# A change to a kernel

A Trainium2 kernel in raw Bass. Each change is traced through the code before it is run; then its result is given, and at the end why.

## The inputs

From the reference program:

~~~python
D_MODEL = 1024
BATCH = 1
SEQ = 1024
DEPTH = 2
DEC_BATCH = 1
DEC_SEQ = 1024
PAST_LEN = 128
N_MIXERS = 2
HEAD_DIM = 64
N_HEADS_A = 16
DILATIONS = ((128, 1), (512, 4), (2048, 16))
N_DIL = len(DILATIONS)
DIL_BLOCK_Q = 64
N_BUCKETS = 32
T5_MAX_DISTANCE = 1024
N_HEADS_B = 16
GRID_W = 64
NA_KH = 8
NA_KW = 16
NA_COL_BLOCK = 16
NA_KEY_COLS = NA_COL_BLOCK + NA_KW
N_GROUPS = 4
EXPERTS_PER_GROUP = 8
N_EXPERTS = N_GROUPS * EXPERTS_PER_GROUP
TOP_K = 2
D_EXPERT = 512
ALPHA = (2 * DEPTH) ** 0.25
BETA = (8 * DEPTH) ** -0.25
N_A_LAYERS = (DEPTH + 1) // 2
N_B_LAYERS = DEPTH // 2
LN_EPS = 1e-5
NEG_INF = -1e30
kernel_name = "hybrid_dilated_neighbourhood_hmoe_encoder"
_drawn_inputs = setup_inputs
def setup_inputs(seed: int = 0) -> dict:
    key = jax.random.key(seed)
    ks = jax.random.split(key, 17)
    f32 = jnp.float32
    def nrm(k, shape, scale):
        return jax.random.normal(k, shape, f32) * scale
    da = N_HEADS_A * HEAD_DIM
    db = N_HEADS_B * HEAD_DIM
    return {
        "x_prompt": nrm(ks[0], (BATCH, SEQ, D_MODEL), 1.0),
        "x_sample": nrm(ks[1], (DEC_BATCH, DEC_SEQ, D_MODEL), 1.0),
        "t5_table": nrm(ks[2], (N_BUCKETS, N_HEADS_A), 0.5),
        "w_qkv_a": nrm(ks[3], (N_A_LAYERS, D_MODEL, N_DIL * 3 * da), D_MODEL ** -0.5),
        "w_o_a": nrm(ks[4], (N_A_LAYERS, da, D_MODEL), BETA * da ** -0.5),
        "w_qkv_b": nrm(ks[5], (N_B_LAYERS, D_MODEL, 3 * db), D_MODEL ** -0.5),
        "w_o_b": nrm(ks[6], (N_B_LAYERS, db, D_MODEL), BETA * db ** -0.5),
        "rpb_b": nrm(ks[7], (N_B_LAYERS, N_HEADS_B, 2 * NA_KH - 1, 2 * NA_KW - 1), 0.5),
        "ln_g": 1.0 + nrm(ks[8], (DEPTH, 2, D_MODEL), 0.02),
        "ln_b": nrm(ks[9], (DEPTH, 2, D_MODEL), 0.02),
        "w_rg": nrm(ks[10], (DEPTH, D_MODEL, N_GROUPS), D_MODEL ** -0.5),
        "b_rg": nrm(ks[11], (DEPTH, N_GROUPS), 0.01),
        "w_re": nrm(ks[12], (DEPTH, D_MODEL, N_EXPERTS), D_MODEL ** -0.5),
        "b_re": nrm(ks[13], (DEPTH, N_EXPERTS), 0.01),
        "w1": nrm(ks[14], (DEPTH, N_EXPERTS, D_MODEL, D_EXPERT), D_MODEL ** -0.5),
        "w3": nrm(ks[15], (DEPTH, N_EXPERTS, D_MODEL, D_EXPERT), D_MODEL ** -0.5),
        "w2": nrm(ks[16], (DEPTH, N_EXPERTS, D_EXPERT, D_MODEL), BETA * D_EXPERT ** -0.5),
    }
def setup_inputs(seed=0):
    import zlib
    import numpy as np
    out = dict(_drawn_inputs(seed))
    spreads = {}
    factors = {'t5_table': 2.685, 'b_rg': 7.175, 'b_re': 6.652}
    for name, (base, spread) in spreads.items():
        noise = np.random.default_rng([zlib.crc32(name.encode()), seed]).standard_normal(out[name].shape)
        drawn = base * np.exp(spread * noise) if base else spread * noise
        out[name] = __import__('jax').numpy.asarray(drawn.astype(out[name].dtype))
    for name, factor in factors.items():
        out[name] = (out[name] * factor).astype(out[name].dtype)
    return out
~~~

## The kernel

This version passes the check below. Parts that the changes do not touch are left out, as marked.

~~~python
from contextlib import ExitStack, contextmanager
import math
import numpy as np
import concourse.bass as bass
from concourse import mybir
F32 = mybir.dt.float32
F32R = mybir.dt.float32r
BF16 = mybir.dt.bfloat16
I32 = mybir.dt.int32
U32 = mybir.dt.uint32
ALU = mybir.AluOpType
ACT = mybir.ActivationFunctionType
AX = mybir.AxisListType
P = 128
D = 1024
KC = D // P
# ... lines 17 to 21 left out
HALF = 512
HEADS = 16
HD = 64
# ... lines 25 to 50 left out
W13_PIECES = 8
# ... lines 52 to 131 left out
    def sem(name):
        taken.append(nc.alloc_semaphore(f"{tag}_{name}"))
        return taken[-1]
# ... lines 135 to 139 left out
def project_qkv(nc, tag, x, w, ident, classes, qT, kT, v, clear=(), bias=None, late=None):
    with ExitStack() as ctx:
        def sb(name, shape, dt=F32):
            return ctx.enter_context(nc.sbuf_tensor(f"{tag}_{name}", shape, dt))
        sem = ctx.enter_context(phase_semaphores(nc, tag))
        n_g = len(classes)
        PASSES = SEQ // HALF
        KH = KC // 2
        COLS = HALF // 2
        PRODUCTS = 7
# ... lines 150 to 162 left out
        x_hi = sb("x_hi", [P, PRODUCTS, KH, HALF], F32R)
        x_lo = sb("x_lo", [P, PRODUCTS, KH, HALF], F32R)
# ... lines 165 to 171 left out
        ps_x = ctx.enter_context(nc.psum_tensor(f"{tag}_ps_x", [P, 2, KH, P], F32))
# ... lines 173 to 276 left out
        with nc.Block() as block:
            @block.gpsimd
            def _(pool):
# ... lines 280 to 333 left out
                def norm_late_rows():
                    pool.memset(late_power[:], -0.5).then_inc(late_ready, 1)
                    pool.wait_ge(x_turned, TILES_OF_PASS)
# ... lines 337 to 355 left out
                if bias:
                    diagonal_bias()
                    pool.wait_ge(x_turned, TILES_OF_PASS)
# ... lines 359 to 363 left out
                if clear:
                    zeros = x_rows[:, 0, 0, 0:2 * P]
                    pool.wait_ge(x_turned, ALL_TILES)
# ... lines 367 to 375 left out
            def _(sp):
                def load_x(c):
# ... lines 378 to 382 left out
                    if x_before(c) is not None:
                        sp.wait_ge(x_turned, x_before(c) + 1)
# ... lines 385 to 400 left out
                def store_result(n, m, u):
# ... lines 402 to 414 left out
                    def store_parts(part, joined, done):
                        part = part[:, u, :].rearrange("c (r i) -> c r i", r=r)
                        if joined:
                            sp.dma_start(rows[HD:3 * HD], part).then_inc(done, 16)
                        else:
                            sp.dma_start(rows[0:HD], part[0:HD]).then_inc(done, 16)
                            sp.dma_start(rows[3 * HD:4 * HD], part[HD:P]).then_inc(done, 16)
# ... lines 422 to 454 left out
            def _(pe):
                def turn(c):
# ... lines 457 to 463 left out
                    for k in range(KH):
                        done = pe.transpose(ps_x[:, c % 2, k, :], x_place(c)[:, 0, bass.ts(k, P)], ident[:])
                    done.then_inc(x_turned, 1)
                def product(p):
# ... lines 468 to 473 left out
                    for u in range(2):
# ... lines 475 to 482 left out
                        for piece in range(1 if kind < 2 else 2):
                            out = bank if kind < 2 else bank[:, bass.ts(piece, COLS)]
                            for k in range(KH):
                                if kind < 2:
                                    own, all_ = bass.ts(u, P), slice(0, HALF)
                                    parts = ((w_hi[:, slot, k, own], x_hi[:, m, k, all_]),
                                             (w_hi[:, slot, k, own], x_lo[:, m, k, all_]),
                                             (w_lo[:, slot, k, own], x_hi[:, m, k, all_]))
                                else:
                                    toks = bass.ts(2 * u + piece, P)
                                    parts = ((x_hi[:, m, k, toks], w_hi[:, slot, k, :]),
                                             (x_hi[:, m, k, toks], w_lo[:, slot, k, :]),
                                             (x_lo[:, m, k, toks], w_hi[:, slot, k, :]))
# ... lines 496 to 520 left out
            def scale_of(kind):
                return HD ** -0.5 if kind == 0 else 1.0
            @block.scalar
            def _(act):
                def w_high(p):
# ... lines 526 to 536 left out
                    act.activation(w_hi[:, p % W_RING], src, ACT.Copy).then_inc(w_hi_done, 1)
                def x_high(c):
# ... lines 539 to 541 left out
                    act.wait_ge(x_turned, c + 1)
                    act.activation(x_hi[:, m, :, bass.ts(t, P)], ps_x[:, c % 2], ACT.Copy).then_inc(x_hi_done, 1)
                def begin(p, u):
# ... lines 545 to 553 left out
                    for row, col in (((0, 0), (1, 1)), ((1, 0),), ((0, 1),))[m]:
                        act.activation(result(row, col, u), ps_out[:, (2 * p + u) % BANKS, :], ACT.Copy
                                       ).then_inc(begun, 1)
                def late_sum(i):
# ... lines 558 to 562 left out
                    act.activation(late_unused, late_rows[i % LATE_RING], ACT.Copy, accum_out=late_total[:, i % 2]
# ... lines 564 to 571 left out
                def finish(p):
# ... lines 573 to 577 left out
                    for u in range(2):
# ... lines 579 to 588 left out
                        act.activation(in_class_order(r, stage[:, u, :].bitcast(F32R), True),
                                       in_class_order(r, result(seq, side, u), False), ACT.Copy, scale=scale_of(kind)
# ... lines 591 to 616 left out
            def _(dve):
                def w_sum(p):
# ... lines 619 to 627 left out
                    dve.tensor_tensor(w_whole[:], w_raw[:, raw_of(n, first_block)],
                                      w_raw[:, raw_of(n, second)], ALU.add if sign > 0 else ALU.subtract
                                      ).then_inc(w_summed, 1)
                def w_low(p):
# ... lines 632 to 635 left out
                    dve.tensor_tensor(w_lo[:, p % W_RING], whole, w_hi[:, p % W_RING].bitcast(F32), ALU.subtract
                                      ).then_inc(w_lo_done, 1)
                def x_low(c):
                    h, m, t = x_tile(c)
                    dve.wait_ge(x_hi_done, c + 1)
                    dve.tensor_tensor(x_lo[:, m, :, bass.ts(t, P)], ps_x[:, c % 2],
                                      x_hi[:, m, :, bass.ts(t, P)].bitcast(F32), ALU.subtract).then_inc(x_lo_done, 1)
                def add(out, a, b, op):
                    dve.tensor_tensor(out, a, b, op).then_inc(added, 1)
                def gather_parts(p, u):
# ... lines 646 to 650 left out
                    if m in (1, 2):
# ... lines 652 to 655 left out
                        add(result(1, 1, u), result(1, 1, u), result(row, col, u),
                            (ALU.subtract, ALU.add)[m - 1])
                        return
                    dve.wait_ge(out_done, 2 * p + u + 1)
                    if m in (4, 5):
                        if m == 5:
                            dve.wait_ge(added, adds_before(p - 1) + 2 * u + 1)
                        add(result(0, 0, u), result(0, 0, u), bank, (ALU.add, ALU.subtract)[m - 4])
# ... lines 664 to 677 left out
                    dve.sem_inc(completed, 1)
                def low_parts(p):
# ... lines 680 to 685 left out
                    for u in range(2):
# ... lines 687 to 690 left out
                        dve.scalar_tensor_tensor(
                            out=in_class_order(r, stage_lo[:, u, :].bitcast(F32R), True),
                            in0=in_class_order(r, result(row, col, u), False), scalar=scale_of(kind),
                            in1=in_class_order(r, stage[:, u, :], True), op0=ALU.mult, op1=ALU.subtract
# ... lines 695 to 788 left out
V_COLS = 2 * HD + 2
LOW = 2 * (HD + 1)
B_COLS = 3 * KEYS + 2 * KEYS + P
W_PARTS = 4
WK = KC // W_PARTS
def diagonal_tiles():
    every = slice(0, P)
    masked = REL - REACH - HD
    out = [(every, slice(0, REACH), 0, masked), (every, slice(REACH, KEYS), 0, REL),
           (every, slice(KEYS, 2 * KEYS), 0, REL - REACH),
           (every, slice(2 * KEYS, 3 * KEYS - REACH), 0, REL - REACH),
           (every, slice(3 * KEYS - REACH, 3 * KEYS), 0, masked)]
    for u in range(2):
        out.append((every, slice((3 + u) * KEYS, (4 + u) * KEYS), 1, REL - P * u))
    out.append((every, slice(5 * KEYS, 5 * KEYS + P), 2, REL))
# ... lines 804 to 811 left out
class MergeInputs:
    ROWS_OF_TILE = 2 * 25 * V_COLS // 2
    def __init__(self, ctx, nc, tag, n_g, w_o, split):
        self.sem = ctx.enter_context(phase_semaphores(nc, tag))
# ... lines 816 to 818 left out
        if split:
            self.wo_hi = ctx.enter_context(nc.sbuf_tensor(f"{tag}_wo_hi", [P, KC, D], F32R))
            self.wo_lo = ctx.enter_context(nc.sbuf_tensor(f"{tag}_wo_lo", [P, KC, D], F32R))
# ... lines 822 to 825 left out
    def part(self, i):
        return slice(WK * i, WK * i + WK)
# ... lines 828 to 841 left out
def dilated_attention(nc, ident, scratch, merge):
# ... lines 843 to 852 left out
    for t in range(SEQ_TILES):
        r, half = t % 4, t // 4
        jobs.append(dict(g=1, t=t, nk=KEYS, bias=(3 + half) * KEYS, chunk=V0[1] + 2 * r,
                         q=slice(half * HALF + r * P, half * HALF + r * P + P), k=lambda x, r=r: of_class(x, 4, r)))
# ... lines 857 to 861 left out
    with ExitStack() as ctx:
        def sb(name, shape, dt=F32):
            return ctx.enter_context(nc.sbuf_tensor(f"da_{name}", shape, dt))
        sem = ctx.enter_context(phase_semaphores(nc, "da"))
# ... lines 866 to 886 left out
        turned = sem("turned")
# ... lines 888 to 895 left out
        with nc.Block() as block:
# ... lines 897 to 901 left out
            def top_rows(g, head):
                to, of = (slice(HD * high_place(kind, head), HD * high_place(kind, head) + HD) for kind in (1, 0))
                return q_top[to, g, head, :].bitcast(F32R), q_cross[of, g, head, :]
            def v_loads(u):
                hp, s = units[u]
                own, to = bass.ts(hp, P), slice(1, 1 + P)
                v0 = scratch.v[s * N_DIL, :, own].rearrange("(c u p) n -> u p c n", u=2, p=HD)
                out = [(v_two[HD:P, s, 0:SEQ_TILES, to], v0[0]), (v_two[0:HD, s, 1:SEQ_TILES + 1, to], v0[1])]
# ... lines 910 to 963 left out
            def _(pool):
                for i, (pad, value) in enumerate((
                        (k_parts[:, 0, :, 0:REACH], 0.0), (k_parts[:, 0, :, REACH + SEQ:K_PAD], 0.0),
                        (v_two[0:HD, :, 0, :], 0.0), (v_two[HD:P, :, SEQ_TILES, :], 0.0),
# ... lines 968 to 983 left out
            def _(pe):
# ... lines 985 to 1001 left out
                def transposes(j):
# ... lines 1003 to 1007 left out
                    for head in range(2):
                        for c in range(nc_):
                            done = pe.transpose(ps_t[:, j % 2, head * nc_ + c, :],
                                                prob[:, j % 2, head, bass.ts(c, P)], ident[:])
                    done.then_inc(turned, 1)
                def outputs(j):
# ... lines 1014 to 1020 left out
                    for head in range(2):
                        own = slice((HD + 1) * head, (HD + 1) * head + HD + 1)
                        for c in range(nc_):
                            for side in range(2):
                                rows_of = bass.ts(side, HD)
                                done = pe.matmul(ps_o[rows_of, j % 2, own], probT[:, j % 4, head * nc_ + c, rows_of],
                                                 v_two[:, u % 2, job["chunk"] + c, own], start=(c == 0),
                                                 stop=(c == nc_ - 1), tile_position=(0, HD * side))
# ... lines 1029 to 1042 left out
            def _(dve):
                dve.memset(q_top[HD:P, :, 0, :], 0.0).then_inc(q_zeroed, 1)
                dve.memset(q_top[0:HD, :, 1, :], 0.0).then_inc(q_zeroed, 1)
                def add_bias(j):
# ... lines 1047 to 1055 left out
                    dve.sem_inc(stepped, 1)
# ... lines 1057 to 1073 left out
            def _(act):
# ... lines 1075 to 1078 left out
                def exps(j):
                    u, n, job = work[j]
                    for head in range(2):
                        act.wait_ge(biased, 2 * j + head + 1)
                        if head == 0 and j >= 2:
                            act.wait_ge(turned, j - 1)
# ... lines 1085 to 1087 left out
                def copy(j):
                    u, n, job = work[j]
                    act.wait_ge(turned, j + 1)
# ... lines 1091 to 1093 left out
                    act.activation(probT[:, j % 4, 0:m, :], ps_t[:, j % 2, 0:m, :], ACT.Copy
# ... lines 1095 to 1109 left out
def merge_and_norm(nc, tag, inputs, x, gain, shift, w_rg, b_rg, w_re, b_re, ident, logits, scratch):
# ... lines 1111 to 1117 left out
    with ExitStack() as ctx:
        def sb(name, shape, dt=F32):
            return ctx.enter_context(nc.sbuf_tensor(f"{tag}_{name}", shape, dt))
        def ps(name, shape):
            return ctx.enter_context(nc.psum_tensor(f"{tag}_{name}", shape, F32))
        sem = inputs.sem
        if inputs.split:
            wo_hi, wo_lo = inputs.wo_hi, inputs.wo_lo
        else:
            wo_hi = sb("wo_hi", [P, KC, D], F32R)
            wo_lo = sb("wo_lo", [P, KC, D], F32R)
        wr = sb("wr", [P, KC, P])
# ... lines 1130 to 1139 left out
        oT_hi = sb("oT_hi", [P, 2, KC, P], F32R)
        oT_lo = sb("oT_lo", [P, 2, KC, P], F32R)
# ... lines 1142 to 1149 left out
        x1T = sb("x1T", [P, KC, P])
        ps_o = ps("ps_o", [P, 2, 4, P])
        ps_x = ps("ps_x", [P, 2, 4, P])
        ps_h = ps("ps_h", [P, H_BANKS, HALF])
        ps_l = ps("ps_l", [P, P])
# ... lines 1155 to 1174 left out
        def spread(w):
            return by_pair(w).unsqueeze(3).to_broadcast([P, PAIRS, 2, HD])
        with nc.Block() as block:
# ... lines 1178 to 1205 left out
            def _(pe):
                def turn_o(t):
                    pe.wait_ge(merges, t + 1)
                    for h in range(2):
                        if t:
                            pe.wait_ge(o_lo, 2 * (t - 1) + h + 1)
                        for k in range(4):
                            done = pe.transpose(ps_o[:, h, k, :], merged[:, t % 2, bass.ts(4 * h + k, P)], ident[:])
                        done.then_inc(o_turned, 1)
                def project(t, h):
# ... lines 1216 to 1219 left out
                    for k in range(KC):
# ... lines 1221 to 1228 left out
                        for m, (stationary, moving) in enumerate(parts):
                            done = pe.matmul(ps_h[:, bank, :], stationary, moving, start=(k == 0 and m == 0),
                                             stop=(k == KC - 1 and m == 2))
                    done.then_inc(projected, 1)
                def turn_x(t):
                    pe.wait_ge(x1_done, t + 1)
                    for h in range(2):
                        if t:
                            pe.wait_ge(x1T_done, 2 * (t - 1) + h + 1)
                        for k in range(4):
                            done = pe.transpose(ps_x[:, h, k, :], x1[:, t % 2, bass.ts(4 * h + k, P)], ident[:])
                        done.then_inc(x1_turned, 1)
                def route(t):
# ... lines 1242 to 1246 left out
                    for k in range(KC):
                        done = pe.matmul(ps_l[:], x1T[:, k, :], wr[:, k, :], start=(k == 0), stop=(k == KC - 1))
# ... lines 1249 to 1263 left out
            def _(act):
# ... lines 1265 to 1268 left out
                def scale(t):
                    if n_g > 1 and t >= ACT_FROM:
                        act.wait_ge(weighted, t + 1)
                        for g in (0, 2):
                            for head in range(HEADS):
                                rows = heads(t % 2, g)[:, head // 2, head % 2, :]
                                done = act.activation(rows, rows, ACT.Copy, scale=weight[:, g, head:head + 1])
                        done.then_inc(scaled, 1)
                def hi(t):
                    for h in range(2):
# ... lines 1279 to 1281 left out
                        act.activation(oT_hi[:, t % 2, 4 * h:4 * h + 4, :], ps_o[:, h], ACT.Copy).then_inc(o_hi, 1)
                def copy_x(t):
                    for h in range(2):
# ... lines 1285 to 1287 left out
                        act.activation(x1T[:, 4 * h:4 * h + 4, :], ps_x[:, h], ACT.Copy).then_inc(x1T_done, 1)
# ... lines 1289 to 1292 left out
                def split_high(i):
                    if not inputs.split:
                        ks = inputs.part(i)
                        act.wait_ge(w_loaded[i], 16)
                        act.activation(wo_hi[:, ks, :], w_raw[:, ks, :], ACT.Copy).then_inc(wo_hi_done, 1)
# ... lines 1298 to 1324 left out
            def _(pool):
                pool.memset(power[:], -0.5).then_inc(ready, 1)
                pool.memset(wr[:], 0.0).then_inc(padded, 1)
                for n, i in enumerate(BY_POOL if not inputs.split else ()):
                    ks = inputs.part(i)
                    pool.wait_ge(wo_hi_done, n + 1)
                    pool.tensor_tensor(wo_lo[:, ks, :], w_raw[:, ks, :], wo_hi[:, ks, :].bitcast(F32), ALU.subtract
# ... lines 1332 to 1337 left out
            def _(dve):
# ... lines 1339 to 1343 left out
                def weigh_first(t):
# ... lines 1345 to 1357 left out
                    dve.tensor_tensor(by_branch(gap[:]), by_pair(low[:]).unsqueeze(1).to_broadcast([P, n_g, PAIRS, 2]),
                                      stat(u, 0), ALU.subtract).then_inc(gapped, 1)
# ... lines 1360 to 1388 left out
                def lo(t):
                    for h in range(2):
                        dve.wait_ge(o_hi, 2 * t + h + 1)
                        at = (slice(None), t % 2, slice(4 * h, 4 * h + 4))
                        dve.tensor_tensor(oT_lo[at], ps_o[:, h], oT_hi[at].bitcast(F32), ALU.subtract
# ... lines 1394 to 1403 left out
                def measure(t):
# ... lines 1405 to 1409 left out
                    dve.sem_inc(stepped, 1)
# ... lines 1411 to 1414 left out
                def centre(t):
# ... lines 1416 to 1423 left out
                    dve.scalar_tensor_tensor(out=centred[:], in0=res[:], scalar=mean_var[:, u, 0:1], in1=gain_sb[:],
                                             op0=ALU.subtract, op1=ALU.mult).then_inc(gained, 1)
# ... lines 1426 to 1443 left out
                def split_low(i):
                    if not inputs.split:
                        ks = inputs.part(i)
                        dve.wait_ge(wo_hi_done, len(BY_POOL) + i + 1)
                        dve.tensor_tensor(wo_lo[:, ks, :], w_raw[:, ks, :], wo_hi[:, ks, :].bitcast(F32), ALU.subtract
# ... lines 1449 to 1479 left out
class Routing:
    def __init__(self, ctx, nc, tag):
        def sb(name, shape, dt=F32):
            return ctx.enter_context(nc.sbuf_tensor(f"{tag}_{name}", shape, dt))
# ... lines 1484 to 1488 left out
class ExpertWeights:
    def __init__(self, ctx, nc, tag, w1, w3, w2):
        sem = ctx.enter_context(phase_semaphores(nc, f"{tag}_raw"))
        self.w1, self.w3, self.w2 = w1, w3, w2
        self.w13_raw = ctx.enter_context(nc.sbuf_tensor(f"{tag}_w13_raw", [P, 2 * W13_PIECES, D], F32))
        self.w2_raw = ctx.enter_context(nc.sbuf_tensor(f"{tag}_w2_raw", [P, W2_PIECES, D], F32))
        self.w_hi = ctx.enter_context(nc.sbuf_tensor(f"{tag}_w_hi", [P, W13_PIECES, D], F32R))
        self.w13_loaded = [sem(f"w13_loaded{i}") for i in range(W13_PIECES // 2)]
        self.w2_loaded = [sem(f"w2_loaded{i}") for i in range(W2_PIECES // 2)]
    def load_w13(self, eng, e, side, i):
        w = (self.w1, self.w3)[i // 2][bass.ds(e, 1), (i % 2) * HALF:(i % 2 + 1) * HALF, :]
        at = side * W13_PIECES + 2 * i
# ... lines 1501 to 1503 left out
    def split_first(self, act, pieces):
        for p in pieces:
            if p % 2 == 0:
                act.wait_ge(self.w13_loaded[p // 2], 32)
            act.activation(self.w_hi[:, p, :], self.w13_raw[:, p, :], ACT.Copy)
# ... lines 1509 to 1511 left out
def route_tokens(nc, tag, routing, weights, const, scratch):
    with ExitStack() as ctx:
        def sb(name, shape, dt=F32):
            return ctx.enter_context(nc.sbuf_tensor(f"{tag}_{name}", shape, dt))
        sem = ctx.enter_context(phase_semaphores(nc, tag))
# ... lines 1517 to 1546 left out
        change, used, new, count, fetch, ahead, after, pack = (sb(n, [1, B]) for n in (
            "change", "used", "new", "count", "fetch", "ahead", "after", "pack"))
# ... lines 1549 to 1573 left out
        with nc.Block() as block:
            @block.sync
            def _(sp):
                loaded = weights.w13_loaded
                for i in range(len(loaded)):
                    sp.sem_inc(loaded[i], 16)
# ... lines 1580 to 1584 left out
            def _(pe):
# ... lines 1586 to 1592 left out
                for i in range(2):
                    done = pe.matmul(ps_expert[:, i], passed_by[:, i:i + 1], const.ident[:, 0:B], start=True, stop=True)
# ... lines 1595 to 1611 left out
            def _(act):
# ... lines 1613 to 1616 left out
                weights.split_first(act, range(W13_PIECES - 2))
                act.wait_ge(expert_turned, 1)
                act.activation(expert_side[:], ps_expert[:], ACT.Copy).then_inc(expert_copied, 1)
                weights.split_first(act, range(W13_PIECES - 2, W13_PIECES))
                act.wait_ge(blocks_marked, 1)
                for t in range(T):
                    act.activation(token_at[:, t], at_block[:, t], ACT.Copy, scale=token[:, t:t + 1]
                                   ).then_inc(tokens_marked, 1)
            @block.gpsimd
            def _(pool):
# ... lines 1627 to 1638 left out
                link(pool.tensor_tensor(change[:, 1:B], expert_side[:, 0, 1:B], expert_side[:, 0, 0:B - 1], ALU.subtract))
# ... lines 1640 to 1657 left out
                pool.wait_ge(weights.w13_loaded[W13_PIECES // 2 - 1], 32)
# ... lines 1659 to 1661 left out
            def _(dve):
# ... lines 1663 to 1678 left out
                dve.tensor_tensor(g_shift[:], g_log, wide(o["g_max"], G), ALU.subtract).then_inc(shifted, 1)
# ... lines 1680 to 1688 left out
                dve.tensor_tensor(o["gap"], o["max2"], o["max1"], ALU.subtract).then_inc(shifted, 1)
# ... lines 1690 to 1703 left out
                tt(starts[:], ends[:], n_rows[:], ALU.subtract)
# ... lines 1705 to 1730 left out
                link(dve.tensor_scalar(o["both"], o["gap_exp"], 1.0, None, ALU.add))
# ... lines 1732 to 1735 left out
                tt(gates_lo[:], gates[:], gates_hi[:].bitcast(F32), ALU.subtract)
# ... lines 1737 to 1757 left out
def closing_programs(sem, space, gain, shift, out, scratch, tiles):
# ... lines 1759 to 1807 left out
    def close_gpsimd(pool):
        pool.sem_inc(rested, 1)
# ... lines 1810 to 1825 left out
    def close_scalar(act):
        def add_up(t):
# ... lines 1828 to 1832 left out
            act.activation(unused[:, 0], rows[:, t % RING], ACT.Copy, accum_out=total[:, t % 2]).then_inc(summed, 1)
# ... lines 1834 to 1885 left out
def experts(nc, tag, routing, weights, ident, scratch, gain, shift, out, tiles):
    with ExitStack() as ctx:
        def sb(name, shape, dt=F32):
            return ctx.enter_context(nc.sbuf_tensor(f"{tag}_{name}", shape, dt))
        def ps(name, shape):
            return ctx.enter_context(nc.psum_tensor(f"{tag}_{name}", shape, F32))
        sem = ctx.enter_context(phase_semaphores(nc, tag))
        FC = D_EXPERT // P
        CHUNK = 11
        W13_LOADS = W13_PIECES // 2
        DVE_LOWS = 6
        POOL_LOWS = W13_PIECES - DVE_LOWS
        W2_LOADS = W2_PIECES // 2
        w13_raw, w2_raw = weights.w13_raw, weights.w2_raw
        w_hi = weights.w_hi
        w2_high = sb("w2_high", [P, W2_PIECES, D], F32R)
        w_lo = sb("w_lo", [P, EXPERT_PIECES, D], F32R)
        x_row = sb("x_row", [P, D])
        column = sb("column", [P, 1], U32)
        y_column = sb("y_column", [P, 1], U32)
        share = sb("share", [P, 1])
        sb("x_shift", [P, 104])
        xT_hi = sb("xT_hi", [P, KC, P], F32R)
        xT_lo = sb("xT_lo", [P, KC, P], F32R)
        gate = sb("gate", [P, D_EXPERT])
# ... lines 1911 to 1925 stand in the diff
        w13_hi = sem("w13_hi")
        dve_lo = sem("dve_lo")
        pool_lo = sem("pool_lo")
        pool_first = sem("pool_first")
        w13_used = sem("w13_used")
        w2_hi = sem("w2_hi")
        w2_lo = sem("w2_lo")
        w2_used = sem("w2_used")
        gated = sem("gated")
        hidden_done = sem("hidden_done")
        h_turned = sem("h_turned")
        h_hi = sem("h_hi")
        h_lo = sem("h_lo")
# ... lines 1939 to 1967 left out
        with nc.Block() as block:
# ... lines 1969 to 1983 left out
                over_blocks(sp, body)
                for i in range(W13_LOADS):
                    sp.wait_ge(w13_loaded[i], 16 * N_EXPERTS + 16)
                close_sync(sp)
            @block.tensor
            def _(pe):
                pe.sem_inc(x_turned, 2)
                pe.sem_inc(w13_used, W13_PIECES)
                pe.sem_inc(w2_used, W2_PIECES)
                pe.sem_inc(h_turned, 1)
                def turn_x(b):
                    pe.wait_ge(x_loaded, 16 * b + 16)
# ... lines 1996 to 2003 stand in the diff
                    m_hi, m_lo = moving
                    pe.matmul(out, hi, m_hi, start=k_first, stop=False)
                    pe.matmul(out, hi, m_lo, start=False, stop=False)
                    return pe.matmul(out, lo, m_hi, start=False, stop=k_last)
                def up(b, n):
                    pe.wait_ge(x_lo, 2 * b + 2)
                    pe.wait_ge(hidden_done, b + 1)
                    for p in range(W13_PIECES):
                        low, each, first_piece = low_of(p)
                        pe.wait_ge(low, each * (n + 1) + p - first_piece + 1)
                        out = (ps_gate, ps_up)[p // 4]
                        for j in range(2):
                            k = 2 * (p % 4) + j
                            cols = bass.ts(j, D_EXPERT)
                            done = products(out[:], (xT_hi[:, k, :], xT_lo[:, k, :]),
                                            (w_hi[:, p, cols], w_lo[:, p, cols]), k == 0, k == KC - 1)
                        done.then_inc(w13_used, 1)
                def down(b, n):
                    pe.wait_ge(h_lo, b + 1)
                    pe.wait_ge(y_done, 2 * b + 2)
                    for k in range(FC):
                        pe.wait_ge(w2_lo, W2_PIECES * (n + 1) + k + 1)
                        p = W13_PIECES + k
# ... lines 2027 to 2031 left out
                def turn_h(b):
# ... lines 2033 to 2035 left out
                    for k in range(FC):
                        done = pe.transpose(ps_h[:, k, :], gate[:, bass.ts(k, P)], ident[:])
# ... lines 2038 to 2048 left out
                pe.sem_inc(freed, 1)
                last = used_blocks(pe) - 1
                down(last, Block(pe, last).count)
            def split_w13(eng, b, n, side, pieces, part):
                for p in pieces:
                    at = side * W13_PIECES + p
                    raw = w13_raw[:, p, :] if first(b) else w13_raw[:, bass.ds(at, 1), :].rearrange("p a n -> p (a n)")
                    if part == "hi":
                        if p % 2 == 0:
                            eng.wait_ge(w13_loaded[p // 2], 16 * n + 16)
                        eng.wait_ge(w13_used, W13_PIECES * b + p + 1)
                        eng.activation(w_hi[:, p, :], raw, ACT.Copy).then_inc(w13_hi, 1)
                    else:
                        eng.wait_ge(w13_hi, W13_PIECES * n + p + 1)
                        eng.tensor_tensor(w_lo[:, p, :], raw, w_hi[:, p, :].bitcast(F32), ALU.subtract
                                          ).then_inc(low_of(p)[0], 1)
            @block.scalar
            def _(act):
                act.sem_inc(w13_hi, 2 * W13_PIECES)
                act.sem_inc(w2_hi, W2_PIECES)
                def split_next(b, at, pieces):
                    with act.If(at.next_new > 0):
                        split_w13(act, b + 1, at.count + at.next_new, at.next_side, pieces, "hi")
                def silu(b):
                    act.wait_ge(w13_used, W13_PIECES * b + W13_PIECES + 4)
# ... lines 2074 to 2083 stand in the diff
                            act.wait_ge(w2_loaded[k // 2], 16 * n)
                        act.wait_ge(w2_used, W2_PIECES * b + k + 1)
                        act.activation(w2_high[:, k, :], w2_raw[:, k, :], ACT.Copy).then_inc(w2_hi, 1)
                def h_parts(b):
                    act.wait_ge(h_turned, b + 2)
                    act.wait_ge(w2_used, W2_PIECES * b + W2_PIECES)
                    act.activation(hT_hi[:], ps_h[:], ACT.Copy).then_inc(h_hi, 1)
                def block_of(b, at):
                    split_next(b, at, range(4))
                    silu(b)
                    split_next(b, at, range(4, 8))
                    x_parts(b + 1)
                    with act.If(at.new > 0):
# ... lines 2097 to 2101 left out
                    h_parts(b - 1)
                    block_of(b, at)
                over_blocks(act, body)
                h_parts(used_blocks(act) - 1)
                close_scalar(act)
            @block.vector
            def _(dve):
                dve.sem_inc(y_done, 2)
                dve.sem_inc(dve_lo, 2 * DVE_LOWS)
                dve.sem_inc(w2_lo, 2 * W2_PIECES)
                dve.sem_inc(hidden_done, 1)
                def multiply(b):
                    dve.wait_ge(gated, b + 1)
# ... lines 2115 to 2125 stand in the diff
                    dve.wait_ge(shared, b + 1)
                    dve.wait_ge(y_stored, 16 * b + 16)
                    dve.wait_ge(w2_used, W2_PIECES * b + 2 * W2_PIECES)
                    for h in range(2):
                        dve.tensor_scalar(y[:, bass.ts(h, HALF)], ps_y[:, h, :], share[:], None, ALU.mult
                                          ).then_inc(y_done, 1)
                def h_parts(b):
                    dve.wait_ge(h_hi, b + 1)
                    dve.tensor_tensor(hT_lo[:], ps_h[:], hT_hi[:].bitcast(F32), ALU.subtract).then_inc(h_lo, 1)
                def split_w2(b, n):
                    for k in range(W2_PIECES):
                        p = W13_PIECES + k
                        dve.wait_ge(w2_hi, W2_PIECES * n + k + 1)
                        dve.tensor_tensor(w_lo[:, p, :], w2_raw[:, k, :], w2_high[:, k, :].bitcast(F32), ALU.subtract
# ... lines 2140 to 2153 left out
                for p in range(DVE_LOWS, W13_PIECES):
                    dve.tensor_tensor(w_lo[:, p, :], w13_raw[:, p, :], w_hi[:, p, :].bitcast(F32), ALU.subtract
# ... lines 2156 to 2166 left out
            def _(pool):
                pool.sem_inc(pool_lo, 2 * POOL_LOWS)
                def gather_x(b):
                    if first(b):
                        pool.indirect_dma_start(out=x_row[:], out_offset=None, in_=scratch.x1,
                                                in_offset=bass.IndirectOffsetOnAxis(ap=routing.tokens[:, 0:1], axis=0)
                                                ).then_inc(x_loaded, 16)
                        pool.sem_inc(picked, 1)
                        return
                    pool.wait_ge(x_turned, 2 * b + 2)
# ... lines 2177 to 2179 left out
                    pool.sem_inc(stepped, 1)
                    pool.indirect_dma_start(out=x_row[:], out_offset=None, in_=scratch.x1,
# ... lines 2182 to 2188 left out
                def add_y_two_before(b):
# ... lines 2190 to 2192 left out
                    pool.sem_inc(stepped, 1)
# ... lines 2194 to 2196 left out
                def rest(b, at):
                    with pool.If(at.next_new > 0):
                        split_w13(pool, b + 1, at.count + at.next_new, at.next_side, range(DVE_LOWS, W13_PIECES), "lo")
# ... lines 2200 to 2205 left out
                pool.sem_inc(y_picked, 1)
# ... lines 2207 to 2212 left out
                for i in range(POOL_LOWS):
                    pool.wait_ge(pool_first, i + 1)
                    pool.sem_inc(pool_lo, 1)
# ... lines 2216 to 2223 left out
                pool.sem_inc(stepped, 1)
# ... lines 2225 to 2227 left out
def grid_attention(nc, ident, scratch, merge):
# ... lines 2229 to 2241 left out
    with ExitStack() as ctx:
        def sb(name, shape, dt=F32):
            return ctx.enter_context(nc.sbuf_tensor(f"ga_{name}", shape, dt))
        sem = ctx.enter_context(phase_semaphores(nc, "ga"))
# ... lines 2246 to 2265 left out
        turned = sem("turned")
# ... lines 2267 to 2273 left out
        with nc.Block() as block:
            def qk_loads(u):
# ... lines 2276 to 2278 left out
                for head in range(2):
                    keep = slice(HD * high_place(1, head), HD * high_place(1, head) + HD)
# ... lines 2281 to 2310 left out
            def _(pool):
# ... lines 2312 to 2314 left out
                for i in range(W_PARTS):
                    ks = merge.part(i)
                    pool.wait_ge(merge.w_loaded[i], 16)
                    pool.tensor_copy(merge.wo_hi[:, ks, :], merge.raw(i)).then_inc(merge.hi_done, 1)
                    pool.wait_ge(merge.hi_done, i + 1)
                    pool.tensor_tensor(merge.wo_lo[:, ks, :], merge.raw(i), merge.wo_hi[:, ks, :].bitcast(F32),
                                       ALU.subtract).then_inc(merge.lo_done, 1)
            @block.tensor
            def _(pe):
# ... lines 2324 to 2339 left out
                def transposes(j):
# ... lines 2341 to 2344 left out
                    for part, chunks in enumerate((range(3), range(3, n))):
                        if j >= 1:
                            pe.wait_ge(turned_sb, 2 * (j - 1) + part + 1)
                        for c in chunks:
                            done = pe.transpose(ps_t[:, part, c - chunks[0], :], prob[:, j % 2, bass.ts(c, P)],
                                                ident[:])
                        done.then_inc(turned, 1)
                def outputs(j):
# ... lines 2353 to 2358 left out
                    own = slice((HD + 1) * head, (HD + 1) * head + HD + 1)
                    for c in range(n):
                        for side in range(2):
                            rows_of = bass.ts(side, HD)
                            done = pe.matmul(ps_o[rows_of, j % 2, own], probT[:, j % 2, c, rows_of],
                                             v_two[:, u % 2, c0 + c, own], start=(c == 0), stop=(c == n - 1),
                                             tile_position=(0, HD * side))
# ... lines 2366 to 2376 left out
            def _(dve):
                dve.memset(q_top[HD:P, :, 0, :], 0.0).then_inc(q_zeroed, 1)
                dve.memset(q_top[0:HD, :, 1, :], 0.0).then_inc(q_zeroed, 1)
                def add_bias(j):
# ... lines 2381 to 2390 left out
                    dve.sem_inc(stepped, 1)
# ... lines 2392 to 2397 left out
                def place(j):
                    u, i, head, c0, n, col, keys_of = work[j]
                    dve.wait_ge(summed, j + 1)
                    own = slice((HD + 1) * head, (HD + 1) * head + HD + 1)
# ... lines 2402 to 2409 left out
            def _(act):
# ... lines 2411 to 2415 left out
                def exps(j):
                    u, i, head, c0, n, col, keys_of = work[j]
                    act.wait_ge(biased, j + 1)
                    if j >= 2:
                        act.wait_ge(turned, 2 * (j - 2) + 2)
                    act.activation(prob[:, j % 2, 0:keys_of], minus_s[:, j % 3, 0:keys_of], ACT.Exp,
                                   bias=rows[:, u % 2, i, LOW + head:LOW + head + 1], scale=-1.0).then_inc(exped, 1)
                def copy(j):
# ... lines 2424 to 2426 left out
                    for part, chunks in enumerate((range(3), range(3, n))):
                        act.wait_ge(turned, 2 * j + part + 1)
                        act.activation(probT[:, j % 2, chunks[0]:chunks[-1] + 1, :],
                                       ps_t[:, part, 0:len(chunks), :], ACT.Copy).then_inc(turned_sb, 1)
# ... lines 2431 to 2440 left out
class Constants:
    def __init__(self, ctx, nc, ident):
        def sb(name, shape, dt=F32):
            return ctx.enter_context(nc.sbuf_tensor(f"const_{name}", shape, dt))
        self.ident = ident
# ... lines 2446 to 2453 left out
def load_constants(nc, const, c_ident, c_iota, c_token, c_less, c_first_row, c_turns):
    loaded, filled = nc.alloc_semaphore("const_loaded"), nc.alloc_semaphore("const_filled")
    with nc.Block() as block:
        @block.sync
        def _(sp):
            sp.dma_start(const.raw[:], c_less).then_inc(loaded, 16)
            sp.dma_start(const.ident[:], c_ident).then_inc(loaded, 16)
# ... lines 2461 to 2466 left out
        def _(act):
            act.wait_ge(loaded, 96)
            act.activation(const.less[:], const.raw[:], ACT.Copy)
            act.activation(const.ones[:], const.ident[:], ACT.Copy, scale=0.0, bias=1.0)
# ... lines 2471 to 2473 left out
def build(nc, a, y):
    scratch = Scratch(nc)
    with nc.sbuf_tensor("ident", [P, P], F32) as ident, ExitStack() as kept:
        const = Constants(kept, nc, ident)
        load_constants(nc, const, a["c_ident"], a["c_iota"], a["c_token"], a["c_less"], a["c_first_row"],
                       a["c_turns"])
        def attend_and_finish(tag, layer, n_g, attention, x, w_o, out, tiles=range(TILES)):
            with ExitStack() as ctx:
                routing = Routing(ctx, nc, tag)
                with ExitStack() as held:
                    inputs = MergeInputs(held, nc, f"{tag}_in", n_g, w_o, n_g == 1)
                    attention(nc, ident, scratch, inputs)
                    merge_and_norm(nc, f"{tag}_mn", inputs, x, a["ln_g"][layer, 0], a["ln_b"][layer, 0],
                                   a["w_rg"][layer], a["b_rg"][layer], a["w_re"][layer], a["b_re"][layer],
                                   ident, routing.logits, scratch)
                with ExitStack() as held:
                    weights = ExpertWeights(held, nc, f"{tag}_ex", a["w1"][layer], a["w3"][layer], a["w2"][layer])
                    route_tokens(nc, f"{tag}_rt", routing, weights, const, scratch)
                    experts(nc, f"{tag}_ex", routing, weights, ident, scratch, a["ln_g"][layer, 1], a["ln_b"][layer, 1],
                            out, tiles)
        bias = BiasWork(scratch, a["rpb_b"][0], a["c_edge"], a["c_inner"], a["t5_table"], a["c_bucket"])
        project_qkv(nc, "qa", a["x"], a["w_qkv_a"][0], ident, TOKEN_CLASSES, scratch.qT, scratch.kT, scratch.v,
# ... lines 2496 to 2498 left out
        project_qkv(nc, "qb", scratch.x2, a["w_qkv_b"][0], ident, (1,), scratch.qT, scratch.kT, scratch.v,
# ... lines 2500 to 2517 left out
~~~

## The check

Each version is built for the chip and then run in the instruction-level simulator with its race detector on. The run must end, and the outputs must be finite and agree with the reference within bounds. A version can fail by a data race, a semaphore race, a deadlock, NaN or inf, wrong values, a read of memory that it has not written, or a refusal by the build. The simulator fills memory that was never written with NaN and refuses most reads of bytes that still belong to an earlier tile.

## Change 1, to the kernel above

~~~diff
--- before.py
+++ after.py
@@ -1911,15 +1911,18 @@
         hT_hi = sb("hT_hi", [P, FC, P], F32R)
         hT_lo = sb("hT_lo", [P, FC, P], F32R)
         y = sb("y", [P, D])
-        ps_x = ps("ps_x", [P, 2, 4, P])
+        ps_x = ps("ps_x", [P, 2, KC, HD])
         ps_gate = ps("ps_gate", [P, D_EXPERT])
         ps_up = ps("ps_up", [P, D_EXPERT])
         ps_h = ps("ps_h", [P, FC, P])
         ps_y = ps("ps_y", [P, 2, HALF])
+        def by_half(turned):
+            return turned.rearrange("p k (r n) -> p r k n", r=2)
         w13_loaded, w2_loaded = weights.w13_loaded, weights.w2_loaded
         picked = sem("picked")
         stepped = sem("stepped")
         x_loaded = sem("x_loaded")
+        x_turning = sem("x_turning")
         x_turned = sem("x_turned")
         x_hi = sem("x_hi")
         x_lo = sem("x_lo")
@@ -1996,8 +1999,12 @@
                     for h in range(2):
                         if not first(b):
                             pe.wait_ge(x_lo, 2 * b + h - 1)
+                        pe.sem_inc(x_turning, 1)
                         for k in range(4):
-                            done = pe.transpose(ps_x[:, h, k, :], x_row[:, bass.ts(4 * h + k, P)], ident[:])
+                            for r in range(2):
+                                toks = bass.ts(r, HD)
+                                done = pe.transpose(ps_x[:, r, 4 * h + k, :], x_row[toks, bass.ts(4 * h + k, P)],
+                                                    ident[toks, toks], tile_position=(HD * r, 0))
                         done.then_inc(x_turned, 1)
                 def products(out, stationary, moving, k_first, k_last):
                     hi, lo = stationary
@@ -2074,10 +2081,9 @@
                     act.wait_ge(h_turned, b + 1)
                     act.activation(gate[:], ps_gate[:], ACT.Silu).then_inc(gated, 1)
                 def x_parts(b):
-                    for h in range(2):
-                        act.wait_ge(x_turned, 2 * b + h + 3)
-                        act.wait_ge(w13_used, W13_PIECES * b + W13_PIECES)
-                        act.activation(xT_hi[:, 4 * h:4 * h + 4, :], ps_x[:, h], ACT.Copy).then_inc(x_hi, 1)
+                    act.wait_ge(x_turned, 2 * b + 4)
+                    act.wait_ge(w13_used, W13_PIECES * b + W13_PIECES)
+                    act.activation(by_half(xT_hi[:]), ps_x[:], ACT.Copy).then_inc(x_hi, 2)
                 def split_w2(b, n):
                     for k in range(W2_PIECES):
                         if k % 2 == 0:
@@ -2115,11 +2121,9 @@
                     dve.wait_ge(w13_used, W13_PIECES * b + 2 * W13_PIECES)
                     dve.tensor_tensor(gate[:], gate[:], ps_up[:], ALU.mult).then_inc(hidden_done, 1)
                 def x_parts(b):
-                    for h in range(2):
-                        dve.wait_ge(x_hi, 2 * b + h + 1)
-                        at = (slice(None), slice(4 * h, 4 * h + 4))
-                        dve.tensor_tensor(xT_lo[at], ps_x[:, h], xT_hi[at].bitcast(F32), ALU.subtract
-                                          ).then_inc(x_lo, 1)
+                    dve.wait_ge(x_hi, 2 * b + 2)
+                    dve.tensor_tensor(by_half(xT_lo[:]), ps_x[:], by_half(xT_hi[:].bitcast(F32)), ALU.subtract
+                                      ).then_inc(x_lo, 2)
                 def outputs(b):
                     dve.wait_ge(y_done, 2 * b + 2)
                     dve.tensor_copy(share[:], routing.shares[:, bass.ds(b, 1)]).then_inc(shared, 1)
~~~

### Trace

1. The diff, hunk by hunk.
- Hunk 1: `ps_x` changes from `[P, 2, 4, P]` to `[P, 2, KC, HD]`; `by_half` views `[p, k, 128]` as `[p, r, k, 64]`; new semaphore `x_turning`.
- Hunk 2: `turn_x` gains `pe.sem_inc(x_turning, 1)` per `h`. Each 128×128 transpose becomes two, of 64 tokens each, into `ps_x[:, r, 4 * h + k, :]` with `tile_position=(HD * r, 0)`.
- Hunk 3: the scalar `x_parts` becomes one copy of all of `ps_x`, waiting `x_turned >= 2 * b + 4`, adding 2 to `x_hi`.
- Hunk 4: the vector `x_parts` becomes one subtract over all of `ps_x`, waiting `x_hi >= 2 * b + 2`, adding 2 to `x_lo`.

2. PSUM space and banks. The old shape is 2·4·128·4 = 4096 bytes per partition; the new one is 2·8·64·4 = 4096 bytes. The total stays 2 + 1 + 1 + 1 + 2 = 7 banks. The meaning of a bank changes: index 1 was `h` and is now `r`. A slice `ps_x[:, r]` is 8·64·4 = 2048 bytes, so both `h = 0` (bytes 0 to 1023 of each slice) and `h = 1` (bytes 1024 to 2047) write into both banks.

3. Operands of the transposes. Input `x_row[toks, ts(4h+k, P)]` is [64, 128], starting at partition 0 or 64. `ident[toks, toks]` is [64, 64] from the same partition and is an identity block. The output is [128, 64] fp32 from partition 0, 256 bytes, inside one bank. The Trainium skill, "TensorE: Matmul & The Clock Gate", requires the tile's row to match the operands' start partition and its column to match the output's start partition: (0, 0) and (64, 0) satisfy both. Do the two row tiles collide? The Trainium skill, "PSUM — Partial Sum Buffer", forbids different row tiles in one bank at once. Here `r = 0` always writes slice 0 and `r = 1` always slice 1, so the two row tiles never share a bank. Each transpose overwrites its own 64 columns and nothing accumulates; clearing written-bits leaves neighbouring data intact.

4. Values. Element `ps_x[p, r, kk, n]` holds `x_row[64r + n, 128kk + p]`. `by_half(xT_hi)[p, r, k, n]` is `xT_hi[p, k, 64r + n]`. Test: p = 5, r = 1, k = 6, n = 3 gives token 67, feature 773, landing at `xT_hi[5, 6, 67]`, the same place as before. The view has three free dims with steps 64, 128, 1 elements, all inside the 1024-element row. The sixteen transposes cover r in 0..1 and kk in 0..7, so every byte read is written first. The vector subtract has one PSUM input and one SBUF input, which is legal.

5. `x_turning`. It starts at 0, gains 2 per block, and no line of the diff waits on it. Being new, it has no other user. It orders nothing as a semaphore. Its effect is to place a sequencer instruction between `pe.wait_ge(x_lo, ...)` and the first transpose; the wait still precedes the transposes on the same queue. The maximum value is below that of `w13_used`. The definition of `phase_semaphores` is left out, so the semaphore budget is not summed.

6. Scalar read after transposes. `pe.sem_inc(x_turned, 2)` seeds 2. Block 0: h = 0 makes 3, h = 1 makes 4. The new wait is 2·0 + 4 = 4, for block 5 it is 14, for the last block L it is 2L + 4: always both halves done. The increment sits on the last transpose, and the TensorE page states that matmuls complete in program order also across tiles, so it covers all earlier ones. The `w13_used` wait that guards `xT_hi` against `up` is kept unchanged.

7. Vector read. `x_hi` goes 0, 2, 4; the wait 2b + 2 is met exactly by the copy of block b. ScalarE and VectorE therefore never read a `ps_x` bank together. `xT_lo` is overwritten after `up(b - 1)` through the chain `w13_used` → copy → `x_hi`, as the copy's wait precedes it. `up` waits `x_lo >= 2 * b + 2`, reached exactly by the subtract of block b.

8. Transposes overwriting `ps_x`. The wait `pe.wait_ge(x_lo, 2 * b + h - 1)` is unchanged. Old meaning for b = 1: h = 0 waits for 1 (half 0 of block 0 read), h = 1 waits for 2. Now h = 0 writes both banks, so it needs the whole of block b − 1 read. Is that still so? `x_lo` now moves 0 → 2 → 4 in single steps of 2. For b = 1, h = 0 the threshold 1 is first satisfied at value 2, by the completion of block 0's subtract. For b = 5 the threshold 9 is satisfied at 10, the subtract of block 4. For the last block 2L − 1 is satisfied at 2L. The subtract follows the scalar copy, so both readers are finished. The data ordering holds.

9. The odd threshold itself. The values 1, 3, 5, ... are never held by `x_lo`; the wait is passed by an increment that jumps over it. Can different increments meet it? There is one incrementer, VectorE, and its increments are chained: the subtract of block b needs `x_hi >= 2b + 2`, which needs `x_turned >= 2b + 4`, which needs the transposes behind this very wait. So only the increment of block b − 1 can release it. Whether a detector objects to a threshold stepped over by a single increment, the Trainium skill does not say. The same page text gives 1 as the usual compute increment; the value 2 on an engine instruction is new in the printed lines, and no hardware rule quoted there is shown to refuse it.

10. Between the halves of one block. After h = 0 raises `x_turned` to 2b + 3, h = 1 writes the same banks. No PSUM reader starts at 2b + 3 any longer. The remaining waiter, `pool.wait_ge(x_turned, 2 * b + 2)` in `gather_x(b)`, means both halves of block b − 1 are turned before `x_row` is overwritten; the counts of `x_turned` are unchanged.

11. Deadlock. The copy now waits for h = 1, which waits `x_lo >= 2b`, supplied by block b − 1's subtract, earlier on VectorE. In the old code the scalar queue also had to pass 2b + 4 before leaving `x_parts`, and the vector queue `x_hi >= 2b + 2`, so no queue blocks on anything new. PE at h = 0 now effectively waits 2b, which it needed at h = 1 anyway. The loop bodies of PE and VectorE that call these functions are left out.

12. Weighing. No fault is certain. The riskiest new access is the h = 0 transpose into both banks, closed by `pe.wait_ge(x_lo, 2 * b + h - 1)` together with `.then_inc(x_lo, 2)`; the row tiles are kept apart by `ps_x[:, r, ...]`. The residual risks are a semaphore-race report on the odd threshold, then a refusal of the tiled transpose. The forecast is that the version passes.

Verdict before the run: it passes the check (chance of passing: 62 in 100).

### Result

The version passed the check. It also gave the right result on a Trainium2 chip.

## Why change 1 passed

A near version failed with a data race:

~~~text
PsumBankConflict: PSUM bank conflict (core 0): Activation READ(a_ex_ps_x) and the earlier PE WRITE(a_ex_ps_x) both use PSUM bank 0, partitions 0-31, and nothing orders them: the earlier instruction is PE instruction #14902 and engine Activation is only synchronized with PE instructions through #14895.
Prior Instruction I-35476 :  PE Matmult out=[dt.float32@a_ex_ps_x_set+448:[[1024, 128], [1, 64]]] in=[dt.float32@ident_set:[[128, 64], [1, 64]], dt.float32@a_ex_x_row_set+896:[[1024, 64], [1, 128]]] start_tensor_calc=True stop_tensor_calc=True is_transpose=True tile_size=(64, 128) tile_position=(0, 0) 
[cut]
~~~

From that version to this one:

~~~diff
--- before.py
+++ after.py
@@ -1923,4 +1923,5 @@
         stepped = sem("stepped")
         x_loaded = sem("x_loaded")
+        x_turning = sem("x_turning")
         x_turned = sem("x_turned")
         x_hi = sem("x_hi")
@@ -1999,4 +2000,5 @@
                         if not first(b):
                             pe.wait_ge(x_lo, 2 * b + h - 1)
+                        pe.sem_inc(x_turning, 1)
                         for k in range(4):
                             for r in range(2):
@@ -2080,9 +2082,7 @@
                     act.activation(gate[:], ps_gate[:], ACT.Silu).then_inc(gated, 1)
                 def x_parts(b):
-                    for h in range(2):
-                        act.wait_ge(x_turned, 2 * b + h + 3)
-                        act.wait_ge(w13_used, W13_PIECES * b + W13_PIECES)
-                        ks = slice(4 * h, 4 * h + 4)
-                        act.activation(by_half(xT_hi[:, ks, :]), ps_x[:, :, ks, :], ACT.Copy).then_inc(x_hi, 1)
+                    act.wait_ge(x_turned, 2 * b + 4)
+                    act.wait_ge(w13_used, W13_PIECES * b + W13_PIECES)
+                    act.activation(by_half(xT_hi[:]), ps_x[:], ACT.Copy).then_inc(x_hi, 2)
                 def split_w2(b, n):
                     for k in range(W2_PIECES):
@@ -2122,9 +2122,7 @@
                     dve.tensor_tensor(gate[:], gate[:], ps_up[:], ALU.mult).then_inc(hidden_done, 1)
                 def x_parts(b):
-                    for h in range(2):
-                        dve.wait_ge(x_hi, 2 * b + h + 1)
-                        ks = slice(4 * h, 4 * h + 4)
-                        dve.tensor_tensor(by_half(xT_lo[:, ks, :]), ps_x[:, :, ks, :],
-                                          by_half(xT_hi[:, ks, :].bitcast(F32)), ALU.subtract).then_inc(x_lo, 1)
+                    dve.wait_ge(x_hi, 2 * b + 2)
+                    dve.tensor_tensor(by_half(xT_lo[:]), ps_x[:], by_half(xT_hi[:].bitcast(F32)), ALU.subtract
+                                      ).then_inc(x_lo, 2)
                 def outputs(b):
                     dve.wait_ge(y_done, 2 * b + 2)
~~~

The new shape `[P, 2, KC, HD]` turns the bank index of `ps_x` from `h` into `r`, so both halves of `turn_x` write both banks. The Trainium skill, "PSUM — Partial Sum Buffer", states the deciding rule: two engines in one bank and quadrant at once collide even on disjoint columns.

The near version kept `act.wait_ge(x_turned, 2 * b + h + 3)` and read `ps_x[:, :, ks, :]`. At `h = 0` that copy runs while the `h = 1` transposes are unordered with it. The message fits. Output offset 448 is 7·64 and input offset 896 is 7·128, with `tile_position=(0, 0)`: `h = 1`, `k = 3`, `r = 0`, the seventh transpose of that half, and #14902 − #14895 = 7. The read is likely the `h = 0` copy. In the original kernel the same wait was safe because `ps_x[:, h]` was a bank of its own.

`act.wait_ge(x_turned, 2 * b + 4)` closes this: all sixteen transposes are done before any read. The single subtract with `dve.wait_ge(x_hi, 2 * b + 2)` and `.then_inc(x_lo, 2)` keeps VectorE apart from ScalarE and makes the unchanged wait `2 * b + h - 1` cover the whole previous block; the near version lacks it too, but its printed message names only the scalar read, so this part is not tested alone.

The trace in hindsight. Steps 6 and 10 decided it, with step 2 on the banks. Step 12 ranked the `h = 0` overwrite riskiest; the near version failed at the read of step 10.

Step 9 is false in "gives 1 as the usual compute increment": the Trainium skill, "Trainium Kernel Development and Optimization", lists "compute semaphores by 1" as a constraint. Page and result disagree here: `.then_inc(x_hi, 2)` was built and gave the right result on the chip.

The result settles that the detector accepts the odd threshold and the build accepts the tiled transposes. Steps 5 and 11 rested on left-out lines, as did "one incrementer" in step 9.

To carry over. When a PSUM tensor is reshaped so that its bank index changes meaning, work out again which banks each producer group and each read touch, and check that every wait which released a reader after part of the writes now covers all writes into the banks it reads.
